# A change to a kernel

A Trainium2 kernel in Tile for eight cores. Each change is traced through the code before it is run; then its result is given, and at the end why.

## The inputs

From the reference program:

~~~python
D_MODEL = 1024
BATCH = 1
SEQ = 2048
DEPTH = 1
N_MIXERS = 4
EPS = 1e-6
Q_BLOCK = 128
CHUNK = 64
ML_HEADS = 8
ML_DV = D_MODEL // ML_HEADS
ML_DQK = D_MODEL // (2 * ML_HEADS)
SB_HEADS = 16
SB_DH = D_MODEL // SB_HEADS
FX_HEADS = 16
FX_DH = D_MODEL // FX_HEADS
GLA_HEADS = 4
GLA_DK = D_MODEL // (2 * GLA_HEADS)
GLA_DV = D_MODEL // GLA_HEADS
GLA_RANK = 16
GLA_TAU = 16.0
D_FF = ((8 * D_MODEL + 3 * 256 - 1) // (3 * 256)) * 256
ML_IN = 2 * ML_HEADS * ML_DQK + 2 * ML_HEADS * ML_DV + 2 * ML_HEADS
SB_IN = 3 * SB_HEADS * SB_DH
FX_IN = 4 * FX_HEADS * FX_DH + FX_HEADS
GLA_IN = 2 * GLA_HEADS * GLA_DK + 2 * GLA_HEADS * GLA_DV + GLA_RANK
kernel_name = 'hybrid_mlstm_stickbreak_fox_gla_trunk'
_drawn_inputs = setup_float32
def setup_float32(seed: int = 0) -> dict:
    key = jax.random.key(0)
    keys = jax.random.split(key, 26)
    f32 = jnp.float32
    def nrm(i, shape, scale):
        return jax.random.normal(keys[i], shape, f32) * scale
    n_ml = len(range(0, DEPTH, N_MIXERS))
    n_sb = len(range(1, DEPTH, N_MIXERS))
    n_fx = len(range(2, DEPTH, N_MIXERS))
    n_gla = len(range(3, DEPTH, N_MIXERS))
    d = D_MODEL
    ml_b_if = jnp.concatenate([
        jnp.broadcast_to(nrm(10, (n_ml, ML_HEADS), 0.1), (n_ml, ML_HEADS)),
        jnp.linspace(3.0, 6.0, ML_HEADS, dtype=f32)[None, :] + nrm(11, (n_ml, ML_HEADS), 0.1)], axis=-1)
    return {
        'x': nrm(0, (BATCH, SEQ, d), 1.0),
        'mix_norm_g': 1.0 + nrm(1, (DEPTH, d), 0.05),
        'ffn_norm_g': 1.0 + nrm(2, (DEPTH, d), 0.05),
        'ffn_w_gate': nrm(3, (DEPTH, d, D_FF), d ** -0.5),
        'ffn_w_up': nrm(4, (DEPTH, d, D_FF), d ** -0.5),
        'ffn_w_down': nrm(5, (DEPTH, D_FF, d), D_FF ** -0.5),
        'ml_w_in': nrm(6, (n_ml, d, ML_IN), d ** -0.5),
        'ml_b_if': ml_b_if,
        'ml_norm_g': 1.0 + nrm(7, (n_ml, ML_HEADS * ML_DV), 0.05),
        'ml_w_out': nrm(8, (n_ml, ML_HEADS * ML_DV, d), (ML_HEADS * ML_DV) ** -0.5),
        'sb_w_in': nrm(9, (n_sb, d, SB_IN), d ** -0.5),
        'sb_w_out': nrm(12, (n_sb, SB_HEADS * SB_DH, d), (SB_HEADS * SB_DH) ** -0.5),
        'fx_w_in': nrm(13, (n_fx, d, FX_IN), d ** -0.5),
        'fx_b_f': jnp.linspace(2.0, 5.0, FX_HEADS, dtype=f32)[None, :] + nrm(14, (n_fx, FX_HEADS), 0.1),
        'fx_q_norm_g': 1.0 + nrm(15, (n_fx, FX_DH), 0.05),
        'fx_k_norm_g': 1.0 + nrm(16, (n_fx, FX_DH), 0.05),
        'fx_w_out': nrm(17, (n_fx, FX_HEADS * FX_DH, d), (FX_HEADS * FX_DH) ** -0.5),
        'gla_w_in': nrm(18, (n_gla, d, GLA_IN), d ** -0.5),
        'gla_w_gate_up': nrm(19, (n_gla, GLA_RANK, GLA_HEADS * GLA_DK), GLA_RANK ** -0.5),
        'gla_b_gate': nrm(20, (n_gla, GLA_HEADS * GLA_DK), 0.1),
        'gla_norm_g': 1.0 + nrm(21, (n_gla, GLA_HEADS * GLA_DV), 0.05),
        'gla_w_out': nrm(22, (n_gla, GLA_HEADS * GLA_DV, d), (GLA_HEADS * GLA_DV) ** -0.5),
    }
def setup_float32(seed=0):
    import zlib
    import numpy as np
    out = dict(_drawn_inputs(seed))
    spreads = {}
    factors = {}
    for name, (base, spread) in spreads.items():
        noise = np.random.default_rng([zlib.crc32(name.encode()), seed]).standard_normal(out[name].shape)
        drawn = base * np.exp(spread * noise) if base else spread * noise
        out[name] = jnp.asarray(drawn.astype(out[name].dtype))
    for name, factor in factors.items():
        out[name] = (out[name] * factor).astype(out[name].dtype)
    return out
def setup_inputs():
    return {k: jnp.asarray(v).astype(jnp.bfloat16) for k, v in setup_float32(0).items()}
~~~

## The kernel

This version passes the check below.

~~~python
from contextlib import ExitStack
from itertools import islice
import numpy as np
import ml_dtypes
import concourse.bass as bass
from concourse import mybir
from concourse.libnrt import (
    PhysicalAddress,
    get_dma_mask_from_physical,
    logical_to_physical_core_id,
)
F32 = mybir.dt.float32
BF16 = mybir.dt.bfloat16
I32 = mybir.dt.int32
ACT = mybir.ActivationFunctionType
ALU = mybir.AluOpType
AX = mybir.AxisListType
ET = mybir.EngineType
N_CORES = 8
P = 128
D = 1024
KT = D // P
T = 256
NT = T // P
H = 8
DK = 64
DV = 128
FF = 2816
NF = FF // P
EPS = 1e-6
NEG = -1.0e30
VS = 130
LW = T + N_CORES + 1
NFIRST = 6
def input_shard_spec():
    return {"x": (None, ("core_a", "core_b", "hbm"), None)}
def _consts():
    c = np.zeros((P, 128 + H * 128 + 4 * 128), np.float32)
    c[:, 0:128] = np.eye(128)
    for part in range(3):
        for h in range(H):
            row = 32 * part + h
            c[row, 128 + h * 128 : 128 + (h + 1) * 128] = 1.0
            base = 128 + H * 128 + (h // 2) * 128 + (h % 2) * 64
            c[row, base : base + 64] = 1.0
    return c.astype(ml_dtypes.bfloat16)
def _rank_masks():
    m = np.zeros((N_CORES, H, 2 * N_CORES), np.float32)
    for r in range(N_CORES):
        m[r, :, :N_CORES] = np.where(np.arange(N_CORES) < r, 0.0, NEG)
        m[r, :, N_CORES:] = np.where(np.arange(N_CORES) < r, 1.0, 0.0)
    return m
def kernel(tc, ins, outs):
    with tc.manual_schedule(engines={ET.PE, ET.Activation, ET.DVE, ET.Pool, ET.SP}):
        _body(tc, ins, outs)
def _body(tc, ins, outs):
    nc = tc.nc
    out = outs[0]
    groups = [list(range(N_CORES))]
    const_d = nc.inline_tensor(_consts(), name="const_tab")
    mask_d = nc.inline_tensor(_rank_masks(), name="rank_tab")
    x_v = ins["x"][0].rearrange("(t p) d -> p t d", p=P)
    w_in = ins["ml_w_in"][0].rearrange("(k p) n -> p k n", p=P)
    w_out = ins["ml_w_out"][0].rearrange("(k p) n -> p k n", p=P)
    w_g = ins["ffn_w_gate"][0].rearrange("(k p) n -> p k n", p=P)
    w_u = ins["ffn_w_up"][0].rearrange("(k p) n -> p k n", p=P)
    w_d = ins["ffn_w_down"][0].rearrange("(k p) n -> p k n", p=P)
    out_v = out[0].rearrange("(r t p) d -> p r t d", p=P, t=NT)
    with (
        tc.tile_pool(name="wts", bufs=12) as wp,
        tc.tile_pool(name="sb", bufs=1) as sb,
        tc.tile_pool(name="sm", bufs=2) as sm,
        tc.tile_pool(name="ps", bufs=1, space=bass.MemoryType.PSUM) as psum,
    ):
        V, S, G_, PE = nc.vector, nc.scalar, nc.gpsimd, nc.tensor
        mm = PE.matmul
        class Ring:
            count = 0
            def __init__(self, banks):
                self.banks, self.i = banks, 0
            def tile(self, shape, dtype, name, tag=None, at=None):
                if at is None:
                    at = self.banks[self.i % len(self.banks)]
                    self.i += 1
                Ring.count += 1
                return psum.tile(shape, dtype, name=name, tag="p%d" % Ring.count, offset=2048 * at)
        ps, pt = Ring(range(6)), Ring((6, 7))
        gn = sb.tile([KT, 2, P], BF16, name="gn")
        G_.dma_start(out=gn[:, 0, :], in_=ins["mix_norm_g"][0].rearrange("(k p) -> k p", p=P))
        G_.dma_start(out=gn[:, 1, :], in_=ins["ffn_norm_g"][0].rearrange("(k p) -> k p", p=P))
        bif = sb.tile([40, 1], BF16, name="bif")
        bsrc = ins["ml_b_if"][0].rearrange("(g h o) -> g h o", g=2, o=1)
        G_.dma_start(out=bif[0:H, :], in_=bsrc[0])
        G_.dma_start(out=bif[32:40, :], in_=bsrc[1])
        gath = sb.tile([H, N_CORES, 2], F32, name="gath")
        recv2 = sb.tile([P, 2, N_CORES, 2, DV + 1], BF16, name="recv2", tag="rh")
        recv = [recv2[:, i] for i in range(2)]
        exch = ExitStack()
        cc = exch.enter_context(
            tc.collective(replica_groups=groups, shared_outs=[gath[:], recv2[:]], sems=3, stream="g")
        )
        S.preload_act_table_set("natural_log_exp_and_others")
        x_sb = sb.tile([P, NT, D], BF16, name="x_sb")
        for t in range(NT):
            nc.sync.dma_start(out=x_sb[:, t, :], in_=x_v[:, t, :])
        cst = sb.tile([P, 128 + H * 128 + 4 * 128], BF16, name="cst")
        S.dma_start(out=cst[:, 0:128], in_=const_d[:, 0:128])
        wif = sb.tile([P, KT, 16], BF16, name="wif")
        S.dma_start(out=wif[:], in_=w_in[:, :, 3072:3088])
        warm = sb.tile([P, 256], BF16, name="warm", tag="PT")
        V.memset(warm[:], 0.5)
        epsc = sb.tile([P, 1], F32, name="epsc")
        V.memset(epsc[:], EPS)
        def walloc(kn, cn):
            return wp.tile([P, kn, cn], BF16, name="w", tag="w")
        def wfill(w, src, k0, c0, parts=1):
            kn, cn = w.shape[1], w.shape[2]
            step = kn // parts
            for i in range(parts):
                nc.sync.dma_start(
                    out=w[:, i * step : (i + 1) * step, :],
                    in_=src[:, k0 + i * step : k0 + (i + 1) * step, c0 : c0 + cn],
                )
            return w
        wk = wfill(walloc(8, 512), w_in, 0, 512, parts=2)
        wv = [wfill(walloc(8, 512), w_in, 0, 1024 + 512 * i) for i in range(2)]
        pid = nc.sync.partition_id()
        rmask = sb.tile([H, 2 * N_CORES], F32, name="rmask")
        nc.sync.dma_start(out=rmask[:], in_=mask_d[bass.ds(pid, 1), :, :].rearrange("a h c -> (a h) c"))
        ident = cst[:, 0:128]
        sel = lambda h: cst[0:72, 128 + h * 128 : 128 + (h + 1) * 128]
        selp = lambda p: cst[0:72, 128 + (H + p) * 128 : 128 + (H + p + 1) * 128]
        wifp = sb.tile([P, KT, 40], BF16, name="wifp")
        G_.memset(wifp[:], 0.0)
        rows = sb.tile([64, T], F32, name="rows")
        G_.memset(rows[:], 0.0)
        zer8 = sb.tile([H, N_CORES], F32, name="zer8")
        G_.memset(zer8[:], 0.0)
        id32 = sb.tile([P, 128], F32, name="id32")
        G_.tensor_copy(id32[:], ident)
        G_.tensor_copy(wifp[:, :, 0:8], wif[:, :, 0:8])
        G_.tensor_copy(wifp[:, :, 32:40], wif[:, :, 8:16])
        bif32 = sb.tile([40, 1], F32, name="bif32")
        G_.tensor_copy(bif32[0:H, :], bif[0:H, :])
        G_.tensor_copy(bif32[32:40, :], bif[32:40, :])
        R3 = sb.tile([96, LW], BF16, name="R3")
        G_.memset(R3[:], 0.0)
        kz = sb.tile([P, H, T], BF16, name="kz", tag="kz")
        G_.memset(kz[:], 0.0)
        vaug = sb.tile([P, NT, H, VS], BF16, name="vaug", tag="vaug")
        G_.memset(vaug[:, :, :, DV : DV + 1], 1.0)
        Cb = sb.tile([P, 4, 2, DV + 1], BF16, name="Cb")
        G_.memset(Cb[:], 0.0)
        gT32 = sb.tile([P, 2 * KT], F32, name="gT32")
        gmix32 = gT32[:, 0:KT]
        gffn32 = gT32[:, KT : 2 * KT]
        pw = ps.tile([P, 256], F32, name="pw", tag="mm")
        def spin(n):
            for _ in range(n):
                mm(pw[:], warm[:, 0:128], warm[:], start=True, stop=True)
        spin(10)
        def rsqrt16(dst, src, n, tag, c=1.0, mid=None):
            y = sm.tile([P, n], F32, name="y", tag=tag + "y")
            a = sm.tile([P, n], F32, name="a", tag=tag + "a")
            magic = float(0x5F3759DF) - 0.5 * np.log2(c) * 2.0**23
            V.tensor_scalar(y[:].bitcast(I32), src.bitcast(I32), -0.5, magic, ALU.mult, ALU.add)
            for sub, d in ((3.0, y[:]), (12.0, dst)):
                if n == 1:
                    V.scalar_tensor_tensor(a[:], y[:], src, y[:], ALU.mult, ALU.mult)
                else:
                    V.scalar_tensor_tensor(a[:], y[:], c, src, ALU.mult, ALU.mult)
                    V.tensor_tensor(a[:], a[:], y[:], ALU.mult)
                V.scalar_tensor_tensor(d, a[:], sub, y[:], ALU.subtract, ALU.mult)
                if mid and sub == 3.0:
                    mid()
        uT = sb.tile([P, KT, T], BF16, name="uT", tag="uT")
        sq = sm.tile([P, D], BF16, name="sq", tag="sq", bufs=1)
        ss = sm.tile([P, 2], F32, name="ss")
        ssv = sm.tile([P, 2], F32, name="ssv")
        def sq_act(t):
            S.activation(sq[:, 0:512], x_sb[:, t, 0:512], ACT.Square, accum_out=ss[:, t : t + 1])
        def sq_dve(t):
            V.scalar_tensor_tensor(
                sq[:, 512:], x_sb[:, t, 512:], 1.0 / D, x_sb[:, t, 512:], ALU.mult, ALU.mult,
                accum_out=ssv[:, t : t + 1],
            )
        def g_transpose(i):
            tg = pt.tile([P, KT], BF16, name="tg", tag="tp")
            PE.transpose(tg[:], gn[:, i, :], ident[0:KT, 0:KT])
            return tg
        sq_dve(0)
        sq_act(0)
        for t in range(NT):
            for half in range(2):
                tp = ps.tile([P, 4, P], BF16, name="tp1", tag="mm")
                for j in range(4):
                    k = half * 4 + j
                    PE.transpose(tp[:, j, :], x_sb[:, t, k * P : (k + 1) * P], ident)
                if (t, half) == (0, 0):
                    tg = g_transpose(0)
                    V.tensor_copy(gmix32, tg[:])
                if half == 1:
                    spin(2 if t == 0 else 4)
                nv = 4 if half == 0 else (2 if t == 1 else 0)
                k0 = half * 4
                if nv:
                    V.tensor_tensor(
                        uT[:, k0 : k0 + nv, t * P : (t + 1) * P], tp[:, 0:nv, :],
                        gmix32[:, k0 : k0 + nv].unsqueeze(2).broadcast_to([P, nv, P]), ALU.mult,
                    )
                for j in range(nv, 4):
                    k = half * 4 + j
                    S.activation(
                        uT[:, k, t * P : (t + 1) * P], tp[:, j, :], ACT.Copy, scale=gmix32[:, k : k + 1]
                    )
        sq_dve(1)
        sq_act(1)
        ms2 = sm.tile([P, 2], F32, name="ms2")
        V.scalar_tensor_tensor(ms2[:], ss[:], 1.0 / D, ssv[:], ALU.mult, ALU.add)
        lnm = sm.tile([P, 2], F32, name="lnm")
        S.activation(lnm[:], ms2[:], ACT.Ln, bias=epsc[:])
        rs = sb.tile([P, 2], F32, name="rs")
        S.activation(rs[:], lnm[:], ACT.Exp, scale=-0.5)
        lnb = sm.tile([P, 2, 40], F32, name="lnb", bufs=1)
        V.tensor_copy(lnb[:], lnm[:].unsqueeze(2).broadcast_to([P, 2, 40]))
        rsh = sb.tile([P, 2], F32, name="rsh")
        V.tensor_scalar(rsh[:], rs[:], 0.5, None, ALU.mult)
        pif = ps.tile([40, T], F32, name="pif", tag="mm")
        for k in range(KT):
            mm(pif[:], wifp[:, k, :], uT[:, k, :], start=(k == 0), stop=(k == KT - 1))
        kT = sb.tile([P, 4, T], BF16, name="kT")
        pks = [ps.tile([P, T], F32, name="pk", tag="mm") for p in range(4)]
        prow = ps.tile([40, T], F32, name="prow", tag="mm")
        for half in range(2):
            for p in range(4):
                for k in range(4 * half, 4 * half + 4):
                    mm(pks[p][:], wk[:, k, p * P : (p + 1) * P], uT[:, k, :], start=(k == 0), stop=(k == KT - 1))
                if (half, p) == (0, 2):
                    for t in range(NT):
                        mm(prow[:, t * P : (t + 1) * P], lnb[:, t, :], id32[:], start=True, stop=True)
        tg = g_transpose(1)
        rsrow = sm.tile([40, T], F32, name="rsrow", bufs=1)
        S.activation(rsrow[:], prow[:], ACT.Exp, scale=-0.5)
        gl = rsrow
        V.tensor_tensor(gl[:], pif[:], rsrow[:], ALU.mult)
        abn = sm.tile([40, 2, T], F32, name="abn", bufs=1)
        ab, mn = abn[32:40, 0, :], abn[32:40, 1, :]
        S.activation(ab, gl[32:40, :], ACT.Abs, bias=bif32[32:40, :])
        S.activation(ab, ab, ACT.Exp, scale=-1.0)
        S.activation(ab, ab, ACT.Ln, bias=1.0)
        S.preload_act_table_set("exp_and_others")
        V.tensor_scalar(mn, gl[32:40, :], bif32[32:40, :], 0.0, ALU.add, ALU.min)
        lnr = sb.tile([H, T], F32, name="lnr")
        V.tensor_scalar(lnr[:], prow[0:H, :], -0.5, None, ALU.mult)
        Fc = sb.tile([H, T], F32, name="Fc")
        V.tensor_tensor_scan(Fc[:], mn, ab, 0.0, ALU.add, ALU.subtract)
        a_r = abn[0:H, 0, :]
        V.scalar_tensor_tensor(a_r, gl[0:H, :], bif32[0:H, :], Fc[:], ALU.add, ALU.subtract)
        Ml = sb.tile([H, T], F32, name="Ml")
        V.tensor_tensor_scan(Ml[:], a_r, a_r, NEG, ALU.max, ALU.max)
        gsend = sb.tile([H, 2], F32, name="gsend")
        V.tensor_copy(gsend[:, 0:1], Fc[:, T - 1 : T])
        V.tensor_copy(gsend[:, 1:2], Ml[:, T - 1 : T])
        V.tensor_tensor(rows[0:H, :], a_r, lnr[:], ALU.add)
        V.tensor_scalar(gffn32, tg[:], 1.0 / 16.0, None, ALU.mult)
        nA = sm.tile([H, 1], F32, name="nA")
        V.tensor_scalar(nA[:], Ml[:, T - 1 : T], -1.0, None, ALU.mult)
        inc = cc.remote_dma_broadcast_einops(gath[:], gsend[:], remote_sem=cc.sems[0], repeat="R p f -> S p R f")
        cc.wait_inc(cc.sems[0], inc, acquire=[gath[:]])
        wq = walloc(8, 512)
        wo = [walloc(8, 512), walloc(8, 512)]
        G_.memset(wq[:, 0, 0:1], 0.0)
        nc.sync.dma_start(out=cst[:, 128:], in_=const_d[:, 128:])
        wfill(wq, w_in, 0, 0)
        wfill(wo[0], w_in, 0, 2048)
        for p in range(4):
            S.activation(kT[:, p, :], pks[p][:], ACT.Copy, scale=DK**-0.5)
            G_.tensor_copy(kz[0:64, 2 * p, :], kT[0:64, p, :])
            G_.tensor_copy(kz[64:128, 2 * p + 1, :], kT[64:128, p, :])
        S.activation(rows[32 : 32 + H, :], rows[0:H, :], ACT.Exp, bias=nA[:])
        aw = sb.tile([P, NT, 64], F32, name="aw")
        kw = sb.tile([P, NT, H, DK], BF16, name="kw")
        def vproj(i, t):
            pv = ps.tile([P, 512], F32, name="pv", tag="mm")
            for k in range(KT):
                mm(pv[:], uT[:, k, t * P : (t + 1) * P], wv[i][:, k, :], start=(k == 0), stop=(k == KT - 1))
            S.activation(
                vaug[:, t, 4 * i : 4 * i + 4, 0:DV], pv[:].rearrange("p (h e) -> p h e", h=4),
                ACT.Copy, scale=rs[:, t : t + 1],
            )
        csend = [sb.tile([P, 2, DV + 1], BF16, name="csend%d" % i) for i in range(2)]
        def states(i):
            for pp in range(2):
                p = 2 * i + pp
                pc = ps.tile([P, 2, DV + 1], F32, name="pc", tag="mm")
                for t in range(NT):
                    mm(
                        pc[:], kw[:, t, 2 * p : 2 * p + 2, :], vaug[:, t, 2 * p : 2 * p + 2, 0 : DV + 1],
                        start=(t == 0), stop=(t == NT - 1),
                    )
                V.tensor_copy(csend[i][0:64, pp, :], pc[0:64, 0, :])
                S.copy(csend[i][64:128, pp, :], pc[64:128, 1, :])
            inc = cc.remote_dma_broadcast_einops(
                recv[i].rearrange("p r a f -> p r (a f)"), csend[i][:].rearrange("p a f -> p (a f)"),
                remote_sem=cc.sems[1 + i], repeat="R p f -> S p R f",
            )
            cc.wait_inc(cc.sems[1 + i], inc, acquire=[recv[i]])
        vproj(0, 0)
        vproj(0, 1)
        inclF = sm.tile([H, N_CORES], F32, name="inclF")
        V.tensor_tensor_scan(inclF[:], gath[:, :, 0], zer8[:], 0.0, ALU.add, ALU.add)
        bj = sm.tile([H, N_CORES], F32, name="bj")
        V.tensor_tensor(bj[:], gath[:, :, 1], inclF[:], ALU.subtract)
        prv = sm.tile([H, N_CORES], F32, name="prv")
        pr = sm.tile([H, 1], F32, name="pr")
        V.scalar_tensor_tensor(
            prv[:], gath[:, :, 0], 1.0, rmask[:, N_CORES:], ALU.mult, ALU.mult, accum_out=pr[:]
        )
        V.tensor_tensor(bj[:], bj[:], gath[:, :, 0], ALU.add)
        V.tensor_tensor(bj[:], bj[:], rmask[:, 0:N_CORES], ALU.add)
        mx = sm.tile([H, 1], F32, name="mx")
        V.reduce_max(mx[:], bj[:], AX.X)
        V.tensor_scalar(mx[:], mx[:], 0.0, None, ALU.max)
        X = sb.tile([H, LW], F32, name="X")
        m_in = X[:, T + N_CORES : LW]
        V.tensor_tensor(m_in, pr[:], mx[:], ALU.add)
        V.tensor_scalar(X[:, T : T + N_CORES], bj[:], mx[:], None, ALU.subtract)
        nM = sb.tile([H, T], F32, name="nM")
        V.tensor_scalar(nM[:], Ml[:], m_in, -1.0, ALU.max, ALU.mult)
        V.tensor_tensor(X[:, 0:T], nM[:], lnr[:], ALU.add)
        tpf = pt.tile([P, NT, 64], F32, name="tpf", tag="tp")
        for t in range(NT):
            PE.transpose(tpf[:, t, :], rows[:, t * P : (t + 1) * P], id32[0:64, 0:64])
        V.tensor_copy(aw[:], tpf[:])
        for t in range(NT):
            tk = pt.tile([P, 4, P], BF16, name="tk", tag="tp")
            for p in range(4):
                PE.transpose(tk[:, p, :], kT[:, p, t * P : (t + 1) * P], ident)
            V.tensor_tensor(
                kw[:, t, :, :],
                tk[:].rearrange("p a (b d) -> p (a b) d", b=2),
                aw[:, t, 32 : 32 + H].unsqueeze(2).broadcast_to([P, H, DK]),
                ALU.mult,
            )
        vproj(1, 0)
        nmx = sb.tile([H, T], F32, name="nmx")
        r1 = sb.tile([H, LW], F32, name="r1")
        V.tensor_copy(R3[0:H, :], X[:])
        V.tensor_tensor(nmx[:], nM[:], Fc[:], ALU.subtract)
        V.tensor_tensor(r1[:], X[:], R3[0:H, :], ALU.subtract)
        V.tensor_scalar(nmx[:], nmx[:], 40.0, None, ALU.min)
        V.tensor_copy(R3[32 : 32 + H, :], r1[:])
        V.tensor_tensor(r1[:], r1[:], R3[32 : 32 + H, :], ALU.subtract)
        V.tensor_copy(R3[64 : 64 + H, :], r1[:])
        states(0)
        ngb = sb.tile([P, D], BF16, name="ngb")
        def wo1_half(i):
            k = slice(4 * i, 4 * i + 4)
            G_.memset(wo[1][:, 4 * i, 0:1], 0.0)
            nc.sync.dma_start(out=wo[1][:, k, :], in_=w_in[:, k, 2560:3072])
        wo1_half(0)
        vproj(1, 1)
        pbg = ps.tile([P, 4, N_CORES + 1], F32, name="pbg", tag="mm")
        for p in range(4):
            mm(pbg[:, p, :], selp(p), R3[0:72, T:LW], start=True, stop=True)
        mcol = sm.tile([P, 4], F32, name="mcol")
        V.tensor_copy(mcol[:], pbg[:, :, N_CORES])
        G = sb.tile([P, 4, N_CORES], F32, name="G")
        S.activation(G[:], pbg[:, :, 0:N_CORES], ACT.Exp)
        wi = sb.tile([P, 4, T], F32, name="wi", tag="u")
        pbs = []
        for p in range(4):
            if p % 2 == 0:
                pbs.append(ps.tile([P, 2, T], F32, name="pb", tag="mm"))
            mm(pbs[-1][:, p % 2, :], selp(p), R3[0:72, 0:T], start=True, stop=True)
        acc = sb.tile([P, 4, DV + 1], F32, name="acc")
        tmp = sb.tile([P, DV + 1], F32, name="tmp")
        J = N_CORES - 1
        def combine(pairs):
            for p in pairs:
                yield lambda p=p: V.tensor_scalar(acc[:, p, :], recv[p // 2][:, 0, p % 2, :], G[:, p, 0:1], None, ALU.mult)
            for j in range(1, J - 1):
                for p in pairs:
                    yield lambda p=p, j=j: V.scalar_tensor_tensor(
                        acc[:, p, :], recv[p // 2][:, j, p % 2, :], G[:, p, j : j + 1], acc[:, p, :],
                        ALU.mult, ALU.add,
                    )
            for p in pairs:
                for hh in range(2):
                    r = slice(64 * hh, 64 * hh + 64)
                    yield lambda p=p, hh=hh, r=r: V.scalar_tensor_tensor(
                        Cb[r, p, hh, :], recv[p // 2][r, J - 1, p % 2, :], G[r, p, J - 1 : J], acc[r, p, :],
                        ALU.mult, ALU.add,
                    )
        def combine_pool(p):
            yield lambda: G_.tensor_scalar(acc[:, p, :], recv[p // 2][:, 0, p % 2, :], G[:, p, 0:1], None, ALU.mult)
            for j in range(1, J):
                yield lambda j=j: G_.tensor_scalar(tmp[:], recv[p // 2][:, j, p % 2, :], G[:, p, j : j + 1], None, ALU.mult)
                if j < J - 1:
                    yield lambda: G_.tensor_tensor(acc[:, p, :], acc[:, p, :], tmp[:], ALU.add)
            for hh in range(2):
                r = slice(64 * hh, 64 * hh + 64)
                yield lambda hh=hh, r=r: G_.tensor_tensor(Cb[r, p, hh, :], acc[r, p, :], tmp[r, :], ALU.add)
        def run(it, n=None):
            for op in it if n is None else islice(it, n):
                op()
        og = sb.tile([P, NT, D], BF16, name="og")
        def oproj(t, i, at=None, mid=None):
            po = ps.tile([P, 512], F32, name="po", at=at)
            for k in range(KT):
                if k == 4 and mid:
                    mid()
                mm(po[:], uT[:, k, t * P : (t + 1) * P], wo[i][:, k, :], start=(k == 0), stop=(k == KT - 1))
            return po
        def gate_tanh(t, po):
            th = sm.tile([P, 512], F32, name="th", tag="no", bufs=2)
            S.activation(th[:], po[:], ACT.Tanh, scale=rsh[:, t : t + 1])
            return th
        def gate_mul(t, i, th):
            c = slice(i * 512, (i + 1) * 512)
            V.scalar_tensor_tensor(og[:, t, c], th[:], 1.0, ngb[:, c], ALU.add, ALU.mult)
        def gate_pool(t, i, th):
            c = slice(i * 512, (i + 1) * 512)
            G_.tensor_scalar(th[:], th[:], 1.0, None, ALU.add)
            G_.tensor_tensor(og[:, t, c], th[:], ngb[:, c], ALU.mult)
        PT = sb.tile([P, H, T + P], BF16, name="PT", tag="PT")
        def decay(p):
            pd = ps.tile([P, 2, T], F32, name="pd")
            for hh in range(2):
                h = 2 * p + hh
                mm(pd[:, hh, :], sel(h), R3[0:72, 0:T], start=(hh == 0), stop=(hh == 1))
            for hh in range(2):
                h = 2 * p + hh
                S.activation(PT[:, h, 0:T], pd[:, hh, :], ACT.Exp, bias=aw[:, 0, h : h + 1])
                S.activation(PT[:, h, T:], pd[:, hh, P:T], ACT.Exp, bias=aw[:, 1, h : h + 1])
        def causal(p):
            blk = PT[:, 2 * p : 2 * p + 2, :].rearrange("p h (b c) -> p h b c", c=P)[:, :, 0:3:2, :]
            G_.affine_select(
                out=blk, in_=blk, pattern=[[0, 2], [0, 2], [1, P]], compare_op=ALU.is_ge, fill=0.0, base=0,
                channel_multiplier=-1,
            )
        def scores(p):
            ops = []
            for h in (2 * p, 2 * p + 1):
                psx = px.tile([P, T + P], F32, name="psx")
                mm(psx[:, 0:T], kz[:, h, 0:P], qT[:, p, :], start=True, stop=False)
                mm(psx[:, T:], kz[:, h, P:T], qT[:, p, P:T], start=False, stop=True)
                ops.append(lambda h=h, psx=psx: V.tensor_tensor(PT[:, h, :], psx[:], PT[:, h, :], ALU.mult))
            ops.append(lambda: V.tensor_tensor(qw[:, p, :], qT[:, p, :], wi[:, p, :], ALU.mult))
            return ops
        qT = sb.tile([P, 4, T], BF16, name="qT")
        qw = sb.tile([P, 4, T], BF16, name="qw")
        def qproj(p):
            pq = ps.tile([P, T], F32, name="pq", tag="mm")
            for k in range(KT):
                mm(pq[:], wq[:, k, p * P : (p + 1) * P], uT[:, k, :], start=(k == 0), stop=(k == KT - 1))
            S.copy(qT[:, p, :], pq[:])
        states(1)
        exch.close()
        wo1_half(1)
        nc.sync.dma_start(out=ngb[:], in_=ins["ml_norm_g"][0:1, :].broadcast_to([P, D]))
        wout = [walloc(8, 512), walloc(8, 512)]
        for i in range(2):
            wfill(wout[i], w_out, 0, 512 * i)
        ff = []
        for f in range(0, 4, 4):
            ff.append((wfill(walloc(8, 4 * P), w_g, 0, f * P), wfill(walloc(8, 4 * P), w_u, 0, f * P)))
        ps.banks, px = (0, 1, 2, 3), Ring((4, 5, 6, 7))
        cpool, cdve1, cdve23 = combine_pool(0), combine([1]), combine([2, 3])
        decay(0)
        run(cdve1)
        for p in range(4):
            S.activation(wi[:, p, :], pbs[p // 2][:, p % 2, :], ACT.Exp, bias=mcol[:, p : p + 1])
        enr = sb.tile([H, T], F32, name="enr")
        S.activation(enr[:], nmx[:], ACT.Exp, scale=2.0)
        qproj(0)
        decay(1)
        qproj(1)
        run(cpool, 2)
        causal(0)
        po = oproj(0, 0)
        run(cpool, 2)
        causal(1)
        run(scores(0))
        qproj(2)
        decay(2)
        run(scores(1))
        qproj(3)
        run(cdve23, 6)
        th00 = gate_tanh(0, po)
        decay(3)
        run(cpool, 2)
        causal(2)
        po = oproj(0, 1)
        run(scores(2))
        run(cpool, 2)
        causal(3)
        run(cdve23, 6)
        run(scores(3))
        run(cdve23)
        run(cpool)
        th01 = gate_tanh(0, po)
        S.preload_act_table_set("silu_and_others")
        gate_pool(0, 0, th00)
        gate_pool(0, 1, th01)
        enm = sb.tile([P, NT, H], F32, name="enm")
        for t in range(NT):
            tpf = ps.tile([P, H], F32, name="tpf")
            PE.transpose(tpf[:], enr[:, t * P : (t + 1) * P], id32[0:H, 0:H])
            V.tensor_copy(enm[:, t, :], tpf[:])
        phs = {}
        sqs = {}
        mss = {}
        for t in range(NT):
            sqs[t] = sm.tile([P, H, DV + 1], F32, name="sqh", tag="sqh", bufs=2)
            mss[t] = sm.tile([P, H], F32, name="ms", tag="ms")
        def pv(t, p, at):
            ph = ps.tile([P, 2, DV + 1], F32, name="ph", at=at)
            phs[t, p] = ph
            for hh in range(2):
                h = 2 * p + hh
                blocks = [(0, 0)] if t == 0 else [(0, P), (1, T)]
                for bi, (s, c) in enumerate(blocks):
                    mm(
                        ph[:, hh, :], PT[:, h, c : c + P], vaug[:, s, h, 0 : DV + 1],
                        start=(hh == 0 and bi == 0), stop=False, skip_group_check=True,
                    )
            mm(
                ph[:], qw[:, p, t * P : (t + 1) * P], Cb[:, p, :, :], start=False, stop=True,
                skip_group_check=True,
            )
            S.activation(sqs[t][:, 2 * p : 2 * p + 2, :], ph[:], ACT.Square)
        hgs = {t: sm.tile([P, D], BF16, name="hg", tag="hg", bufs=2) for t in range(NT)}
        scs = {}
        def reduces(t, pairs):
            for p in pairs:
                V.reduce_sum(mss[t][:, 2 * p : 2 * p + 2], sqs[t][:, 2 * p : 2 * p + 2, 0:DV], AX.X)
        def head_scale(t, mid=None):
            dd = sm.tile([P, H], F32, name="dd")
            V.tensor_tensor(dd[:], sqs[t][:, :, DV], enm[:, t, :], ALU.max)
            V.scalar_tensor_tensor(dd[:], dd[:], EPS * DV, mss[t][:], ALU.mult, ALU.add)
            scs[t] = sm.tile([P, H], F32, name="sc")
            rsqrt16(scs[t][:], dd[:], H, "n8", 8.0, mid)
        def applies(t, heads):
            for h in heads:
                V.scalar_tensor_tensor(
                    hgs[t][:, h * DV : (h + 1) * DV], phs[t, h // 2][:, h % 2, 0:DV], scs[t][:, h : h + 1],
                    og[:, t, h * DV : (h + 1) * DV], ALU.mult, ALU.mult,
                )
        def applies_act(t, heads):
            c = slice(heads[0] * DV, (heads[-1] + 1) * DV)
            for h in heads:
                S.activation(
                    hgs[t][:, h * DV : (h + 1) * DV], phs[t, h // 2][:, h % 2, 0:DV], ACT.Copy,
                    scale=scs[t][:, h : h + 1],
                )
            V.tensor_tensor(hgs[t][:, c], hgs[t][:, c], og[:, t, c], ALU.mult)
        h_sb = sb.tile([P, NT, D], F32, name="h_sb")
        u2 = sb.tile([P, NT, D], BF16, name="u2", tag="u")
        u2T = sb.tile([P, KT, T], BF16, name="u2T", tag="uT")
        ss2s = {}
        def hg_transpose(t, banks):
            hgT = sm.tile([P, KT, P], BF16, name="hgT", bufs=2)
            def step(half, copy=V.tensor_copy):
                tp = ps.tile([P, 4, P], BF16, name="tp", at=banks[half])
                for j in range(4):
                    k = half * 4 + j
                    PE.transpose(tp[:, j, :], hgs[t][:, k * P : (k + 1) * P], ident)
                copy(hgT[:, 4 * half : 4 * half + 4, :], tp[:])
            return hgT, step
        def w_out_half(t, hgT, i, at, mid=None, when=4):
            if i == 0:
                ss2s[t] = sm.tile([P, 2], F32, name="ss2")
            py = ps.tile([P, 512], F32, name="py", at=at)
            for k in range(KT):
                if k == when and mid:
                    mid()
                mm(py[:], hgT[:, k, :], wout[i][:, k, :], start=(k == 0), stop=(k == KT - 1))
            return py
        def residual(t, i, py):
            hs = h_sb[:, t, i * 512 : (i + 1) * 512]
            V.tensor_tensor(hs, py[:], x_sb[:, t, i * 512 : (i + 1) * 512], ALU.add)
            sq2 = sm.tile([P, 512], BF16, name="sq2", tag="sq", bufs=1)
            S.activation(sq2[:], hs, ACT.Square, accum_out=ss2s[t][:, i : i + 1])
        def rms2(t):
            ss2 = ss2s[t]
            sst = sm.tile([P, 2], F32, name="sst")
            V.tensor_scalar(sst[:, 0:1], ss2[:, 0:1], 1.0 / D, EPS, ALU.mult, ALU.add)
            V.scalar_tensor_tensor(sst[:, 1:2], ss2[:, 1:2], 1.0 / D, sst[:, 0:1], ALU.mult, ALU.add)
            rs2 = sm.tile([P, 1], F32, name="rs2")
            rsqrt16(rs2[:], sst[:, 1:2], 1, "n1")
            V.tensor_scalar(u2[:, t, 0:512], h_sb[:, t, 0:512], rs2[:], None, ALU.mult)
            S.activation(u2[:, t, 512:], h_sb[:, t, 512:], ACT.Copy, scale=rs2[:])
        def u2_transpose(t):
            for half in range(2):
                tp = pt.tile([P, 4, P], BF16, name="tp", tag="tp")
                for j in range(4):
                    k = half * 4 + j
                    PE.transpose(tp[:, j, :], u2[:, t, k * P : (k + 1) * P], ident)
                k0 = half * 4
                nv = 4 if half == 0 else 1
                V.tensor_tensor(
                    u2T[:, k0 : k0 + nv, t * P : (t + 1) * P], tp[:, 0:nv, :],
                    gffn32[:, k0 : k0 + nv].unsqueeze(2).broadcast_to([P, nv, P]), ALU.mult,
                )
                for j in range(nv, 4):
                    k = half * 4 + j
                    S.activation(
                        u2T[:, k, t * P : (t + 1) * P], tp[:, j, :], ACT.Copy, scale=gffn32[:, k : k + 1]
                    )
        def pv0_late():
            pv(0, 2, 2)
            pv(0, 3, 3)
        pv(0, 0, 0)
        pv(0, 1, 1)
        reduces(0, (0, 1))
        po10 = oproj(1, 0, at=4, mid=pv0_late)
        gate_pool(1, 0, gate_tanh(1, po10))
        pv(1, 0, 6)
        pv(1, 1, 7)
        reduces(0, (2, 3))
        head_scale(0, mid=lambda: reduces(1, (0, 1)))
        applies(0, range(4))
        applies_act(0, range(4, 8))
        po11 = oproj(1, 1, at=5)
        gate_pool(1, 1, gate_tanh(1, po11))
        hgT0, tr0 = hg_transpose(0, (0, 2))
        hgT1, tr1 = hg_transpose(1, (0, 2))
        pv(1, 2, 4)
        tr0(0)
        reduces(1, (2,))
        pv(1, 3, 1)
        tr0(1)
        reduces(1, (3,))
        head_scale(1)
        applies(1, range(4))
        applies_act(1, range(4, 8))
        py0 = w_out_half(0, hgT0, 0, 5)
        py1 = w_out_half(0, hgT0, 1, 3, mid=lambda: tr1(0, S.copy), when=7)
        tr1(1, S.copy)
        residual(0, 0, py0)
        residual(0, 1, py1)
        rms2(0)
        pt.banks = (0, 2)
        ps.banks = (1, 3, 4, 5, 6, 7)
        residual(1, 0, w_out_half(1, hgT1, 0, 6))
        residual(1, 1, w_out_half(1, hgT1, 1, 7, mid=lambda: u2_transpose(0), when=6))
        hidT = sb.tile([P, NF, T], BF16, name="hidT", tag="rh")
        def ffn(f, c0, cn):
            wg, wu = ff[f // 4]
            j = f % 4
            pg = ps.tile([P, cn], F32, name="pg", tag="mm")
            for k in range(KT):
                mm(pg[:], wg[:, k, j * P : (j + 1) * P], u2T[:, k, c0 : c0 + cn], start=(k == 0), stop=(k == KT - 1))
            pu = ps.tile([P, cn], F32, name="pu", tag="mm")
            for k in range(KT):
                mm(pu[:], wu[:, k, j * P : (j + 1) * P], u2T[:, k, c0 : c0 + cn], start=(k == 0), stop=(k == KT - 1))
            sg = sm.tile([P, T], BF16, name="sg")
            S.activation(sg[:, 0:cn], pg[:], ACT.Silu)
            V.tensor_tensor(hidT[:, f, c0 : c0 + cn], pu[:], sg[:, 0:cn], ALU.mult)
        for f in range(4, NF, 4):
            n = min(4, NF - f)
            ff.append((wfill(walloc(8, n * P), w_g, 0, f * P), wfill(walloc(8, n * P), w_u, 0, f * P)))
        rms2(1)
        for f in range(NFIRST):
            if f == NFIRST - 1:
                u2_transpose(1)
            ffn(f, 0, P)
        for f in range(NFIRST):
            ffn(f, P, P)
        for f in range(NFIRST, NF):
            ffn(f, 0, T)
        wd = []
        for f in range(0, NF, 4):
            n = min(4, NF - f)
            wd.append(wfill(walloc(n, D), w_d, f, 0))
        pieces = [(0, 0, 512), (0, 512, 512), (1, 0, 512), (1, 512, 256), (1, 768, 256)]
        obs = []
        for i, (t, c0, cn) in enumerate(pieces):
            py = ps.tile([P, cn], F32, name="py2", tag="mm")
            for f in range(NF):
                mm(
                    py[:], hidT[:, f, t * P : (t + 1) * P], wd[f // 4][:, f % 4, c0 : c0 + cn],
                    start=(f == 0), stop=(f == NF - 1),
                )
            ob = sb.tile([P, cn], BF16, name="ob%d" % i, tag=("kz", "vaug", "PT", "ob3", "ob4")[i])
            V.tensor_tensor(ob[:], py[:], h_sb[:, t, c0 : c0 + cn], ALU.add)
            obs.append(ob)
        bufs = [wp.tile([P, N_CORES, cn], BF16, name="og_all", tag="w") for _, _, cn in pieces]
        with tc.collective(
            replica_groups=groups, shared_outs=[b[:] for b in bufs], sems=len(pieces), stream="o"
        ) as cc:
            for arm in tc.SwitchCoreId([ET.Pool, ET.SP], n=256):
                rank = arm.logical % N_CORES
                base = arm.logical - rank
                phys = [
                    logical_to_physical_core_id(base + r, arm.node_id_4, trn_type="TRN2") for r in range(N_CORES)
                ]
                if rank:
                    pa = PhysicalAddress.from_phys(phys[0], node_id=arm.node_id_4)
                    mask = get_dma_mask_from_physical(phys[rank], phys[0])
                    for i, (t, c0, cn) in enumerate(pieces):
                        cc.remote_dma(
                            bufs[i][:, rank, :], obs[i][:], remote_sem=cc.sems[i],
                            pid=pa.pnc, routing_id=pa.rid, dma_engine_mask=mask,
                        )
                else:
                    cc.wait_entry_barrier(synchronizes=[b[:] for b in bufs])
                    total = sum(
                        get_dma_mask_from_physical(phys[r], phys[0]).bit_count() for r in range(1, N_CORES)
                    )
                    for i, (t, c0, cn) in enumerate(pieces):
                        cc.wait_inc(cc.sems[i], total, acquire=[bufs[i][:]])
                        nc.sync.dma_start(out=out_v[:, 0, t, c0 : c0 + cn], in_=obs[i][:])
                        nc.sync.dma_start(out=out_v[:, 1:, t, c0 : c0 + cn], in_=bufs[i][:, 1:, :])
~~~

## The check

Each version is built for the chip and then run in the instruction-level simulator with its race detector on. The run must end, and the outputs must be finite and agree with the reference within bounds. A version can fail by a data race, a semaphore race, a deadlock, NaN or inf, wrong values, a read of memory that it has not written, or a refusal by the build. The simulator fills memory that was never written with NaN and refuses most reads of bytes that still belong to an earlier tile. Tile gives a tile its slot at its first write; tiles of one tag take their slots in the order in which the code first writes them, while other ready work may be reordered; a deadlock over slots is found when the kernel is built.

## Change 1, to the kernel above

~~~diff
--- before.py
+++ after.py
@@ -280,8 +280,8 @@
         S.activation(rows[32 : 32 + H, :], rows[0:H, :], ACT.Exp, bias=nA[:])
         aw = sb.tile([P, NT, 64], F32, name="aw")
         kw = sb.tile([P, NT, H, DK], BF16, name="kw")
-        def vproj(i, t):
-            pv = ps.tile([P, 512], F32, name="pv", tag="mm")
+        def vproj(i, t, at=None):
+            pv = ps.tile([P, 512], F32, name="pv", at=at)
             for k in range(KT):
                 mm(pv[:], uT[:, k, t * P : (t + 1) * P], wv[i][:, k, :], start=(k == 0), stop=(k == KT - 1))
             S.activation(
@@ -342,7 +342,8 @@
                 aw[:, t, 32 : 32 + H].unsqueeze(2).broadcast_to([P, H, DK]),
                 ALU.mult,
             )
-        vproj(1, 0)
+        vproj(1, 0, 2)
+        ps.i = 0
         nmx = sb.tile([H, T], F32, name="nmx")
         r1 = sb.tile([H, LW], F32, name="r1")
         V.tensor_copy(R3[0:H, :], X[:])
@@ -359,19 +360,19 @@
             G_.memset(wo[1][:, 4 * i, 0:1], 0.0)
             nc.sync.dma_start(out=wo[1][:, k, :], in_=w_in[:, k, 2560:3072])
         wo1_half(0)
-        vproj(1, 1)
-        pbg = ps.tile([P, 4, N_CORES + 1], F32, name="pbg", tag="mm")
+        vproj(1, 1, 3)
+        pbg = ps.tile([P, 4, N_CORES + 1], F32, name="pbg", at=7)
         for p in range(4):
             mm(pbg[:, p, :], selp(p), R3[0:72, T:LW], start=True, stop=True)
         mcol = sm.tile([P, 4], F32, name="mcol")
         V.tensor_copy(mcol[:], pbg[:, :, N_CORES])
         G = sb.tile([P, 4, N_CORES], F32, name="G")
         S.activation(G[:], pbg[:, :, 0:N_CORES], ACT.Exp)
-        wi = sb.tile([P, 4, T], F32, name="wi", tag="u")
+        wi = sb.tile([P, 4, T], BF16, name="wi", tag="u")
         pbs = []
         for p in range(4):
             if p % 2 == 0:
-                pbs.append(ps.tile([P, 2, T], F32, name="pb", tag="mm"))
+                pbs.append(ps.tile([P, 2, T], F32, name="pb", at=5 + p // 2))
             mm(pbs[-1][:, p % 2, :], selp(p), R3[0:72, 0:T], start=True, stop=True)
         acc = sb.tile([P, 4, DV + 1], F32, name="acc")
         tmp = sb.tile([P, DV + 1], F32, name="tmp")
@@ -455,6 +456,7 @@
             for k in range(KT):
                 mm(pq[:], wq[:, k, p * P : (p + 1) * P], uT[:, k, :], start=(k == 0), stop=(k == KT - 1))
             S.copy(qT[:, p, :], pq[:])
+        ps.banks, px, ps.i = (0, 1, 2, 3), Ring((4, 5, 6, 7)), 0
         states(1)
         exch.close()
         wo1_half(1)
@@ -465,43 +467,41 @@
         ff = []
         for f in range(0, 4, 4):
             ff.append((wfill(walloc(8, 4 * P), w_g, 0, f * P), wfill(walloc(8, 4 * P), w_u, 0, f * P)))
-        ps.banks, px = (0, 1, 2, 3), Ring((4, 5, 6, 7))
         cpool, cdve1, cdve23 = combine_pool(0), combine([1]), combine([2, 3])
         decay(0)
         run(cdve1)
+        decay(1)
+        run(cpool, 2)
+        causal(0)
+        run(cpool, 2)
+        causal(1)
+        run(cpool)
+        qproj(0)
         for p in range(4):
             S.activation(wi[:, p, :], pbs[p // 2][:, p % 2, :], ACT.Exp, bias=mcol[:, p : p + 1])
+            if p == 1:
+                qproj(1)
         enr = sb.tile([H, T], F32, name="enr")
         S.activation(enr[:], nmx[:], ACT.Exp, scale=2.0)
-        qproj(0)
-        decay(1)
-        qproj(1)
-        run(cpool, 2)
-        causal(0)
+        run(cdve23)
         po = oproj(0, 0)
-        run(cpool, 2)
-        causal(1)
-        run(scores(0))
+        s0 = scores(0)
+        th00 = gate_tanh(0, po)
+        decay(2)
+        causal(2)
         qproj(2)
-        decay(2)
+        run(s0)
         run(scores(1))
+        decay(3)
+        causal(3)
+        gate_pool(0, 0, th00)
         qproj(3)
-        run(cdve23, 6)
-        th00 = gate_tanh(0, po)
-        decay(3)
-        run(cpool, 2)
-        causal(2)
-        po = oproj(0, 1)
         run(scores(2))
-        run(cpool, 2)
-        causal(3)
-        run(cdve23, 6)
-        run(scores(3))
-        run(cdve23)
-        run(cpool)
+        s3 = []
+        po = oproj(0, 1, mid=lambda: s3.extend(scores(3)))
+        run(s3)
         th01 = gate_tanh(0, po)
         S.preload_act_table_set("silu_and_others")
-        gate_pool(0, 0, th00)
         gate_pool(0, 1, th01)
         enm = sb.tile([P, NT, H], F32, name="enm")
         for t in range(NT):
~~~

### Trace

1. The hunks in order.
 - `vproj` gains `at=None`; the tile drops its `tag="mm"`, a parameter `Ring.tile` never reads.
 - `vproj(1, 0, 2)` pins PSUM bank 2, then `ps.i = 0`.
 - `vproj(1, 1, 3)` pins bank 3, `pbg` bank 7, the two `pb` tiles banks 5 and 6; `wi` becomes BF16 (tag "u").
 - `ps.banks` and `px` are set before `states(1)` instead of after the weight fills, and `ps.i = 0` is added to them.
 - The attention section is reordered: `decay`, `causal`, `qproj`, `combine`, `scores`, `oproj`, `gate_pool`. `scores(3)` is issued inside `oproj(0, 1)`.

2. Ring before the change point. `pw` takes index 0 (bank 0), four `tp1` banks 1 to 4, `pif` 5, `pks` 0 to 3, `prow` 4, `vproj(0,0)` index 11, bank 5, `vproj(0,1)` index 12, bank 0. The `pt` ring: `g_transpose(0)` 6, `g_transpose(1)` 7, `tpf` 6, `tk` at t=0 bank 7, `tk` at t=1 bank 6.

3. Does a pinned tile land on a live one? Bank 2 held `pks[2]`, last read by the `kT` activation, issued before `vproj(1,0)`. `states(0)` at indices 0 and 1 takes bank 0, where `vproj(0,1)` was drained by its ACT copy, and bank 1, where `pks[1]` was drained. Bank 3 held `pks[3]`, drained the same way. Every last reader precedes the new writer in the code, so the wait for the slot can be met.

4. `pbg` on bank 7: `tk` at t=0 is last read by the `kw` multiply for t=0, earlier. `pb` at `5 + p // 2` is reached for p=0 (bank 5) and p=2 (bank 6). Bank 5 held `vproj(0,0)`, drained; bank 6 held `tk` at t=1, read by the second `kw` multiply. A `pb` is 2*256*4 = 2048 bytes, exactly one bank; `pbg` is 4*9*4 = 144 bytes. Does any `pt` tile come later and meet these? The next `pt` use is `u2_transpose`, after `pt.banks = (0, 2)`. No overlap.

5. Two `start=True` matmuls share each `pb`. The Trainium skill's PSUM page says that the flag clears written-bits over the bank and quadrants but not data. Each half is a single matmul, with nothing accumulated afterwards, so the first half survives.

6. Ring after the reset, banks (0,1,2,3): `states(1)` 0, 1; `decay(0)` 2; `decay(1)` 3; `qproj(0)` 0; `qproj(1)` 1; `oproj(0,0)` 2; `decay(2)` 3; `qproj(2)` 0; `decay(3)` 1; `qproj(3)` 2; `oproj(0,1)` 3; the two `tpf` 0, 1. The index ends at 14.
 Predecessors: `states(1)` follows the `csend[0]` copies; `decay(0)` and `decay(1)` follow the ACT drains of `vproj(1,0)` and `vproj(1,1)`; `qproj(0)` and `qproj(1)` follow the `csend[1]` copies; `oproj(0,0)` follows the `decay(0)` exponentials; `decay(2)` follows those of `decay(1)`; `qproj(3)` follows `gate_tanh(0, po)`, which is issued before it; `oproj(0,1)` follows the exponentials of `decay(2)`. All readers are issued ahead.

7. `px` banks: `scores(0)` 4, 5; `scores(1)` 6, 7; `scores(2)` 4, 5; `scores(3)` 6, 7. Bank 4 held `prow`, long drained. Bank 5 held `pbs[0]` and bank 6 `pbs[1]`: is either still wanted by `wi`? The loop of four `wi` activations ends before `s0 = scores(0)`, so both are finished by code order. Bank 7 held `pbg`, read by `mcol` and `G`. `scores(2)` needs the multiplies of `s0`; `run(s0)` precedes it. `scores(3)` needs those of `scores(1)`; that run also precedes it.

8. Is the delayed `s0` list harmful? Its PE matmuls are issued at once and its DVE multiplies after `qproj(2)`. The lambdas bind `h` and `psx` by default arguments, and p is the closure of one call. `s3.extend(scores(3))` likewise fills the list at `k == 4`, before `run(s3)`. The interleaved groups lie in bank 3 and banks 6, 7, so no written-bits are shared.

9. Data order for each pair. `causal(0)` and `causal(1)` follow `decay(0)` and `decay(1)` and precede `run(s0)` and `run(scores(1))`. `causal(2)` precedes `run(scores(2))`; `causal(3)` precedes `run(s3)`. Each `qT` slice is copied by `qproj(p)` ahead of its `scores(p)` matmuls, and `wi[:, p]` ahead of the `qw` multiply.

10. Could the queues close a cycle? ACT runs: decay 0, decay 1, qT0, wi0, wi1, qT1, wi2, wi3, enr, th00, decay 2, qT2, decay 3, qT3, th01. Pool runs: two `cpool` operations, `causal(0)`, two more, `causal(1)`, the remaining ten of fourteen, `causal(2)`, `causal(3)`, `gate_pool(0,0)`. DVE runs: `cdve1`, `cdve23`, `s0`, scores 1, 2, 3.
 PE waits on DVE first at `scores(2)`. DVE there waits on `causal(0)` and `causal(1)`, which need `decay(0)` and `decay(1)` on ACT and the `cpool` operations ahead of them on Pool. `gate_pool(0,0)` needs th00, which needs `oproj(0,0)`, earlier on PE. Each edge points backwards in code order.

11. `run(cdve23)` now precedes all score multiplies, so DVE stalls until `recv[1]` arrives. Can a peer hold that up for ever? Its send and `cc.wait_inc` are in `states(1)`, ahead of every moved operation, and DVE's `csend[1]` copies are ahead too. No core's send depends on its own receipt of `recv[1]`. The combine generators still write disjoint pairs of `acc` and `Cb`; `tmp` is Pool's alone. `Cb` is complete before `pv(0, 0, 0)`.

12. `wi` as BF16: ACT writes 2-byte data to SBUF and DVE multiplies it with bf16 `qT`, both legal. It takes 2048 bytes in a slot that `u2` already sizes at 4096. Rounding is about 2^-9 relative, and `qw` is rounded to bf16 afterwards anyway, so the loss is of the same size as one already present. `u2` first writes the slot after the `qw` reads.

13. `gate_pool(0, 0, th00)` reads `ngb`, loaded after `exch.close()`, and th00. Tag "no" has two slots, th00 and th01; later tanh tiles come after both `gate_pool` calls. Tanh and Exp run before the `silu_and_others` preload, as required; the Trainium skill's ScalarE page lists tanh in the exp set.

14. The tail. `ps.i` is 14 when banks become (1,3,4,5,6,7), so the first `pg` is at 14 % 6 = 2, bank 4, then 5, 6, 7. Bank 4 held `ph` of (1,2), read by `applies_act(1, range(4, 8))`; banks 5, 6 and 7 held `py` tiles read by `residual`. All come before `ffn`. Earlier, `pv0_late` takes banks 2 and 3 after qT3 and th01, `po10` takes bank 4 after `run(scores(2))`, and `pv(1,0)` and `pv(1,1)` take 6 and 7 after `run(s3)`. All close.

15. Weighing: no fault was found on any path. The riskiest new access is `scores(0)` and `scores(1)` writing banks 5 and 6, where the `pb` tiles sit. It is closed by the `wi` activation loop, which now ends before `s0 = scores(0)`. A small doubt stays with bf16 `wi` against the unseen bounds. The forecast is a pass.

Verdict before the run: it passes the check (chance of passing: 91 in 100).

### Result

The version passed the check.

## Why change 1 passed

A near version deadlocked:

~~~text
concourse.bass_interp.DeadlockException: Deadlock detected!
Tile pc_451 (needed by I-452, InstMatmult from kernel.py::297) is waiting for a slot of tag 'p26' of pool 'ps' (bufs=1); live tiles on the bytes of that tag's free slots: pb_439.
If tiles on the same bytes must be live at the same time, give one of them other bytes, for example with offset= or a larger ring window.
Core 0, ins I-453, InstMatmult from kernel.py::297 deadlocked waiting for instruction I-452, InstMatmult from kernel.py::297 to start in instruction I-453
Core 0, ins I-454, InstTensorCopy from kernel.py::301 deadlocked waiting for instruction I-453, InstMatmult from kernel.py::297 to complete in instruction I-454
[cut]
~~~

From that version to this one (the hunks that bear on the fault; 4 others are left out):

~~~diff
--- before.py
+++ after.py
@@ -343,5 +343,6 @@
                 ALU.mult,
             )
-        vproj(1, 0)
+        vproj(1, 0, 2)
+        ps.i = 0
         nmx = sb.tile([H, T], F32, name="nmx")
         r1 = sb.tile([H, LW], F32, name="r1")
@@ -360,6 +361,6 @@
             nc.sync.dma_start(out=wo[1][:, k, :], in_=w_in[:, k, 2560:3072])
         wo1_half(0)
-        vproj(1, 1)
-        pbg = ps.tile([P, 4, N_CORES + 1], F32, name="pbg", at=4)
+        vproj(1, 1, 3)
+        pbg = ps.tile([P, 4, N_CORES + 1], F32, name="pbg", at=7)
         for p in range(4):
             mm(pbg[:, p, :], selp(p), R3[0:72, T:LW], start=True, stop=True)
@@ -456,4 +457,5 @@
                 mm(pq[:], wq[:, k, p * P : (p + 1) * P], uT[:, k, :], start=(k == 0), stop=(k == KT - 1))
             S.copy(qT[:, p, :], pq[:])
+        ps.banks, px, ps.i = (0, 1, 2, 3), Ring((4, 5, 6, 7)), 0
         states(1)
         exch.close()
@@ -466,7 +468,5 @@
         for f in range(0, 4, 4):
             ff.append((wfill(walloc(8, 4 * P), w_g, 0, f * P), wfill(walloc(8, 4 * P), w_u, 0, f * P)))
-        ps.banks, px = (0, 1, 2, 3), Ring((4, 5, 6, 7))
         cpool, cdve1, cdve23 = combine_pool(0), combine([1]), combine([2, 3])
-        ps.i = 0
         decay(0)
         run(cdve1)
~~~

The place that could most easily have broken is the bank `states(1)` draws. Both `pb` tiles are read only by the `wi` activations, issued after `states(1)`. ACT meets `S.copy(csend[i][64:128, pp, :], pc[64:128, 1, :])` of `states(1)` first, and that copy needs `pc`. So `pc` must never land on bank 5 or 6.

In the passing version `ps.banks, px, ps.i = (0, 1, 2, 3), Ring((4, 5, 6, 7)), 0` stands before `states(1)`, which therefore takes banks 0 and 1, both released by earlier copies.

The near version still had the six-bank ring there. Its draws number 13 before `vproj(1, 0)` (index 13, bank 1); `states(0)` takes 14 and 15 (banks 2, 3), `vproj(1, 1)` 16 (bank 4), the pinned `pbg` none. `states(1)` draws 17, and 17 % 6 is bank 5, where the first `pb` is live. Counting `Ring.count` makes that `pc` the 26th tile, the message's 'p26', and the message names `pb_439` as the live tile. The ACT half of the cycle is likely, since the printed message names only PE instructions and a tensor copy.

The rule is the message's: a tile waits for the live tile on its bytes. The order comes from the code.

The trace in hindsight. The forecast was right. Step 6 decided it, placing `states(1)` on banks 0 and 1, with step 7 on the `pb` banks.

Step 10 is false in "PE waits on DVE first at `scores(2)`": `qproj(0)` already waits on bank 0 for the DVE copy into `csend[1]`, as step 6 says. The cycle search survives.

Step 13 is false in "Tanh and Exp run before the `silu_and_others` preload": `gate_tanh(1, po10)` and `gate_tanh(1, po11)` come after it.

Step 4 asked only about later `pt` tiles, and step 15 ranked the score tiles riskiest; the near run points to `pc` on bank 5. The pass settles the doubt over bf16 `wi` for this check's bounds; the chip was not run.

To carry over. When some PSUM tiles are pinned to banks while others are drawn from a rotating ring, count the ring index at every draw between the pinned tile's write and its last read, and check that no draw lands on its bank when the reader is queued behind that draw's own consumers.
